# A change to a kernel

A Trainium2 kernel in Tile for eight cores. Each change is traced through the code before it is run; then its result is given, and at the end why.

## The inputs

From the reference program:

~~~python
D_MODEL = 2048
BATCH = 1
SEQ = 128
DEPTH = 1
DEC_BATCH = 1
DEC_SEQ = 256
PAST_LEN = 128
GRID_W = 64
HEAD_DIM = 128
W_A = D_MODEL // 4
W_B = D_MODEL // 4
W_C = D_MODEL // 4
W_D = D_MODEL // 4
N_HEADS_A = W_A // HEAD_DIM
N_HEADS_B = W_B // HEAD_DIM
N_GROUPS_D = 4
GROUP_D = W_D // N_GROUPS_D
POOL_WINDOWS = (2, 4, 8, 16)
CHUNK_A = 64
CHUNK_B = 128
CONV_W = 3
D_FF = 5632
EPS = 1e-6
SPLIT_SIZES = (W_A,) * 5 + (W_B,) * 2 + (W_C,) * 3 + (W_D,)
D_IN = sum(SPLIT_SIZES)
SPLIT_POINTS = [int(v) for v in np.cumsum(SPLIT_SIZES)[:-1]]
kernel_name = 'hymba_style_diffusion_hgrn2_sgu_conv_pool_step'
_first_inputs = setup_float32
_narrow_inputs = setup_float32
~~~

The reference program's inputs, by name, type and shape, before any split over the cores:

~~~text
x_prompt: bfloat16 [1, 128, 2048]
x_sample: bfloat16 [1, 256, 2048]
c: bfloat16 [1, 2048]
state_hgrn: bfloat16 [1, 1, 2, 4, 128, 128]
c_ctx: bfloat16 [2048]
w_ada: bfloat16 [1, 2048, 12288]
b_ada: bfloat16 [1, 12288]
norm_mix: bfloat16 [1, 2048]
norm_ffn: bfloat16 [1, 2048]
w_in: bfloat16 [1, 2048, 5632]
lb_logits: bfloat16 [1, 2, 512]
hgrn_norm: bfloat16 [1, 512]
sgu_norm: bfloat16 [1, 512]
w_sgu: bfloat16 [1, 4, 128, 128]
b_sgu: bfloat16 [1, 4, 128]
w_conv_c: bfloat16 [1, 3, 512]
w_pool: bfloat16 [1, 4, 128, 128]
pool_scale: bfloat16 [1, 512]
w_out: bfloat16 [1, 2048, 2048]
w_up: bfloat16 [1, 2048, 11264]
w_conv_ffn: bfloat16 [1, 3, 11264]
w_down: bfloat16 [1, 5632, 2048]
norm_final: bfloat16 [2048]
~~~

## The kernel

This version passes the check below.

~~~python
import numpy as np
import ml_dtypes
import concourse.bass as bass
import concourse.tile as tile
from concourse import mybir
BF = mybir.dt.bfloat16
F32 = mybir.dt.float32
U8 = mybir.dt.uint8
AF = mybir.ActivationFunctionType
OP = mybir.AluOpType
AX = mybir.AxisListType
EPS = 1e-6
GROUPS = [list(range(8))]
def input_shard_spec():
    return {}
def _pos_table():
    q = 512
    freq = np.exp(-np.log(10000.0) * np.arange(q, dtype=np.float32) / q).astype(np.float32)
    r = np.arange(4, dtype=np.float32)[:, None] * freq[None]
    c = np.arange(64, dtype=np.float32)[:, None] * freq[None]
    ra = np.concatenate([np.sin(r), np.cos(r)], -1)
    ca = np.concatenate([np.sin(c), np.cos(c)], -1)
    ta = ra.T.reshape(8, 128, 4).transpose(1, 0, 2).reshape(128, 32)
    tb = ca.T.reshape(8, 128, 64).transpose(1, 0, 2).reshape(128, 512)
    return np.concatenate([ta, tb], 1).astype(ml_dtypes.bfloat16)
def _band(T, w):
    m = np.zeros((T, T), np.float32)
    for t in range(T):
        lo, hi = max(t - w // 2, 0), min(t + w // 2, T)
        m[t, lo:hi] = 1.0 / (hi - lo)
        m[t, t] -= 1.0
    return m.T
def _band_table():
    out = np.zeros((4, 128, 640), np.float32)
    for g, w in enumerate((2, 4, 8, 16)):
        out[g, :, :128] = _band(128, w)
        b = _band(256, w)
        out[g, :, 128:384] = b[:128]
        out[g, :, 384:640] = b[128:]
    return out.reshape(512, 640).astype(ml_dtypes.bfloat16)
LEVELS = (1, 2, 4, 8, 16, 32, 64)
def _mask_table():
    i = np.arange(128)
    out = np.zeros((128, 7, 128), np.uint8)
    for n, m in enumerate(LEVELS):
        same = (i[:, None] // (2 * m)) == (i[None, :] // (2 * m))
        other = (i[:, None] // m) != (i[None, :] // m)
        out[:, n, :] = (same & other)
    return out.reshape(128, 7 * 128)
def view(t, off, dims):
    a = t[:]
    return bass.AP(a.tensor, a.offset + off, [list(a.ap[0])] + [list(d) for d in dims])
def kernel(tc, ins, outs):
    nc = tc.nc
    V, S, G, T = nc.vector, nc.scalar, nc.gpsimd, nc.tensor
    posd = nc.inline_tensor(_pos_table(), name="pos_tab")
    bandd = nc.inline_tensor(_band_table(), name="band_tab")
    maskd = nc.inline_tensor(_mask_table(), name="mask_tab")
    identd = nc.inline_tensor(np.eye(128, dtype=np.float32).astype(ml_dtypes.bfloat16), name="ident_tab")
    wq = []
    hold = []
    def wload(out, in_, eng=None):
        i = (eng or nc.sync).dma_start(out, in_)
        if hold:
            tc.add_manual_dep(i.ins, hold.pop().ins.name,
                              mybir.DependencyInfo(mybir.DependencyClass.Sync, mybir.DependencyReason.DATA),
                              reason="hold")
        if len(wq) >= 4:
            tc.add_manual_dep(i.ins, wq[-4].ins.name,
                              mybir.DependencyInfo(mybir.DependencyClass.Sync, mybir.DependencyReason.DATA),
                              reason="pace")
        wq.append(i)
        return i
    import contextlib
    es = contextlib.ExitStack()
    with es:
        pers = es.enter_context(tc.tile_pool(name="pers", bufs=1))
        psb = es.enter_context(tc.tile_pool(name="psb", bufs=5, space=bass.MemoryType.PSUM))
        pst = es.enter_context(tc.tile_pool(name="pst", bufs=3, space=bass.MemoryType.PSUM))
        def big():
            return psb.tile([128, 512], F32, name="big")
        def sml():
            return pst.tile([128, 512], F32, name="sml")
        def bigb():
            return psb.tile([128, 1024], BF, name="bigb", tag="big")
        def smlb():
            return pst.tile([128, 1024], BF, name="smlb", tag="sml")
        ET = mybir.EngineType
        man = tc.manual_schedule(engines={ET.PE, ET.DVE, ET.Activation, ET.SP, ET.Pool})
        man.__enter__()
        warm = pers.tile([128, 512], BF, name="warm")
        V.memset(warm[:], 0.0)
        scr = pers.tile([128, 2], F32, name="scr")
        V.memset(scr[:], 0.0)
        ident = pers.tile([128, 128], BF, name="ident")
        nc.sync.dma_start(ident[:], identd[:])
        vp = pers.tile([32, 128], BF, name="vp")
        vb = pers.tile([8, 256], BF, name="vb")
        vw = pers.tile([3, 2, 704], BF, name="vw")
        vwc = pers.tile([3, 2, 64], BF, name="vwc")
        vh = pers.tile([6, 128], BF, name="vh")
        def table(fn):
            S.activation(scr[:, 1:2], scr[:, 0:1], fn)
        early_cm = tc.tile_pool(name="early", bufs=1)
        early = early_cm.__enter__()
        xna = early.tile([128, 3, 2048], BF, name="xna", tag="xh")
        xn = [xna[:, i, :] for i in range(3)]
        sq = nc.scalar.dma_start
        gq = nc.gpsimd.dma_start
        wload(xn[1], ins["x_sample"][0, 0:128, :])
        wload(xn[2], ins["x_sample"][0, 128:256, :])
        wload(xn[0], ins["x_prompt"][0])
        post = early.tile([128, 544], BF, name="post")
        sq(post[:], posd[:])
        sq(vp[0:16, :], ins["c_ctx"][:].rearrange("(k p) -> k p", p=128))
        sq(vp[16:32, :], ins["c"][0].rearrange("(k p) -> k p", p=128))
        table(AF.Silu)
        pid = nc.partition_id()
        role = pid % 2
        hd = pid // 2
        wps0 = big()
        def heat(n):
            for _ in range(n):
                T.matmul(wps0[:], warm[:, 0:128], warm[:])
        heat(7)
        e1 = early.tile([128, 8, 8], F32, name="e1")
        cc1 = tc.collective(replica_groups=GROUPS, shared_outs=[e1[:]], sems=1)
        cc = cc1.__enter__()
        ones = pers.tile([128, 128], BF, name="ones")
        G.memset(ones[:], 1.0)
        ones32 = pers.tile([128, 128], F32, name="ones32")
        G.memset(ones32[:], 1.0)
        mhalf = pers.tile([128, 3], F32, name="mhalf")
        G.memset(mhalf[:], -0.5)
        gq(vb[0:6, :], ins["b_ada"][0].rearrange("(m c) -> m c", m=6)[:, bass.ds(pid * 256, 256)])
        gq(vb[6:7, :], ins["norm_mix"][0:1, bass.ds(pid * 256, 256)])
        gq(vb[7:8, :], ins["norm_ffn"][0:1, bass.ds(pid * 256, 256)])
        wada = ins["w_ada"][0].rearrange("(k p) (m c) -> p k m c", p=128, m=6)
        wa1 = early.tile([128, 16, 2, 256], BF, name="wa1")
        for m in (1, 0):
            for g in range(4):
                wload(wa1[:, g * 4:(g + 1) * 4, m, :], wada[:, g * 4:(g + 1) * 4, m, bass.ds(pid * 256, 256)])
        win = early.tile([128, 16, 6, 128], BF, name="win")
        winv = ins["w_in"][0].rearrange("(k p) c -> p k c", p=128)
        CA = [2, 3, 0, 1, 10, 4]
        CB = [6, 8, 9, 5, 7, 10]
        coff = [role * ((b - a) * 512) + hd * 128 + a * 512 if b >= a else hd * 128 + a * 512 - role * ((a - b) * 512)
                for a, b in zip(CA, CB)]
        for j in range(2):
            wload(win[:, 0:4, j, :], winv[:, 0:4, bass.ds(coff[j], 128)])
        def rsqrt3(ssq, n, name, pool, dt=F32):
            t = pool.tile([128, 3], F32, name=name + "_t")
            V.tensor_scalar(t[:], ssq, 1.0 / n, EPS, OP.mult, OP.add)
            r = pool.tile([128, 3], dt, name=name + "_r")
            G.tensor_tensor(r[:], t[:], mhalf[:], OP.pow)
            return r
        xT = early.tile([128, 16, 384], BF, name="xT", tag="xTm")
        posx = early.tile([128, 2, 8, 2, 64], BF, name="posx", tag="posx")
        for c in range(2):
            V.tensor_copy(posx[:, c], view(post, c * 2, [[4, 8], [1, 2], [0, 64]]))
        id32 = pers.tile([128, 128], F32, name="id32")
        V.tensor_copy(id32[:], ident[:])
        gram = big()
        def flip(c):
            for g in range(2):
                ps = bigb() if c != 1 else smlb()
                for k in range(8):
                    T.transpose(ps[:, k * 128:(k + 1) * 128], xn[c][:, (g * 8 + k) * 128:(g * 8 + k + 1) * 128], ident[:])
                dst = xT[:, g * 8:(g + 1) * 8, c * 128:(c + 1) * 128]
                if c == 0:
                    cp = S.copy if g == 0 else V.tensor_copy
                    cp(dst, ps[:].rearrange("p (k t) -> p k t", k=8))
                else:
                    o4 = dst.rearrange("p k (r t) -> p k r t", r=2)
                    i4 = ps[:].rearrange("p (k r t) -> p k r t", k=8, r=2)
                    if g == 0:
                        pa = posx[:, c - 1]
                    else:
                        pa = view(post, 32, [[64, 8], [0, 2], [1, 64]])
                    V.tensor_tensor(o4, i4, pa, OP.add)
        def squares(c):
            for k in range(16):
                sl = xT[:, k, c * 128:(c + 1) * 128]
                T.matmul(gram[:, c * 128:(c + 1) * 128], sl, sl, start=(k == 0), stop=(k == 15))
        flip(1)
        flip(2)
        squares(1)
        flip(0)
        squares(2)
        vps = smlb()
        T.transpose(vps[:, 0:32], vp[:, :], ident[0:32, 0:32])
        for j in range(2):
            T.transpose(vps[:, 32 + j * 8:40 + j * 8], vb[:, j * 128:(j + 1) * 128], ident[0:8, 0:8])
        vpT = pers.tile([128, 48], F32, name="vpT")
        V.tensor_copy(vpT[:], vps[:, 0:48])
        vbT = vpT[:, 32:48].rearrange("p (j m) -> p m j", j=2)
        cvT = pers.tile([128, 32], BF, name="cvT")
        S.activation(cvT[:], vpT[:, 0:32], AF.Silu)
        cvk = cvT[:].rearrange("p (v k) -> p k v", v=2)
        squares(0)
        gd = early.tile([128, 3, 128], F32, name="gd", tag="gd")
        V.tensor_tensor(gd[:], gram[:, 0:384].rearrange("p (c t) -> p c t", c=3),
                        id32[:].unsqueeze(1).to_broadcast([128, 3, 128]), OP.mult)
        ssq1 = early.tile([128, 3], F32, name="ssq1")
        V.reduce_sum(ssq1[:], gd[:], axis=AX.X)
        r1 = rsqrt3(ssq1[:], 2048.0, "r1", early, BF)
        mp = sml()
        def gemv1(m, g):
            for k in range(g * 4, g * 4 + 4):
                for j in range(2):
                    mj = m * 2 + j
                    T.matmul(mp[:, mj * 2:mj * 2 + 2], wa1[:, k, m, j * 128:(j + 1) * 128], cvk[:, k, :],
                             start=(m == 1 and k == 0 and j == 0), stop=(m == 0 and k == 15 and j == 1))
        for g in range(4):
            gemv1(1, g)
        for g in range(2):
            gemv1(0, g)
        rps = big()
        for c in range(3):
            T.matmul(rps[:, c * 128:(c + 1) * 128], r1[:, c:c + 1].to_broadcast([128, 128]), ident[:])
        for g in range(2, 4):
            gemv1(0, g)
        heat(8)
        rb1 = early.tile([128, 384], BF, name="rb1")
        S.copy(rb1[:], rps[:, 0:384])
        hT = early.tile([128, 16, 384], BF, name="hT", tag="xh")
        def norm_h(g):
            V.tensor_tensor(hT[:, g * 4:(g + 1) * 4, :], xT[:, g * 4:(g + 1) * 4, :],
                            rb1[:].unsqueeze(1).to_broadcast([128, 4, 384]), OP.mult)
        norm_h(0)
        pay1 = early.tile([128, 2, 2, 2], F32, name="pay1")
        V.tensor_tensor(pay1[:], mp[:, 0:8].rearrange("p (m j v) -> p m j v", m=2, v=2),
                        vbT[:, 0:2, :].unsqueeze(3).to_broadcast([128, 2, 2, 2]), OP.add)
        ipay = V.scalar_tensor_tensor(pay1[:, 1], pay1[:, 1], 1.0,
                                      vbT[:, 6, :].unsqueeze(2).to_broadcast([128, 2, 2]), OP.add, OP.mult)
        for g in range(1, 4):
            norm_h(g)
        cc.remote_dma_broadcast_einops(e1[:], pay1[:].rearrange("p m j v -> p (m j v)"), remote_sem=cc.sems[0],
                                       repeat="R p f -> S p R f")
        gq(vh[0:1, :], ins["hgrn_norm"][0:1, bass.ds(hd * 128, 128)])
        gq(vh[1:2, :], ins["sgu_norm"][0:1, bass.ds(hd * 128, 128)])
        gq(vh[2:3, :], ins["pool_scale"][0:1, bass.ds(hd * 128, 128)])
        gq(vh[3:6, :], ins["w_conv_c"][0, :, bass.ds(hd * 128, 128)])
        wcf = ins["w_conv_ffn"][0].rearrange("t (m c) -> t m c", m=2)
        gq(vw[:], wcf[:, :, bass.ds(pid * 704, 704)])
        gq(vwc[:], wcf[:, :, bass.ds(pid * 704 + 640, 64)])
        cc.wait_inc(cc.sems[0], 16, acquire=[e1[:]])
        cc1.__exit__(None, None, None)
        xown = pers.tile([128, 2, 384], BF, name="xown")
        hold.append(ipay)
        for g in range(1, 4):
            for j in range(2):
                wload(win[:, g * 4:(g + 1) * 4, j, :], winv[:, g * 4:(g + 1) * 4, bass.ds(coff[j], 128)])
        for j in range(2, 6):
            for g in range(4):
                wload(win[:, g * 4:(g + 1) * 4, j, :], winv[:, g * 4:(g + 1) * 4, bass.ds(coff[j], 128)])
        maskt = early.tile([128, 7, 128], U8, name="maskt")
        gq(maskt[:], maskd[:].rearrange("p (l s) -> p l s", l=7))
        wpool = early.tile([128, 128], BF, name="wpool")
        gq(wpool[:], ins["w_pool"][0].rearrange("g c o -> (g c) o")[bass.ds(hd * 128, 128), :])
        wsgu = early.tile([128, 128], BF, name="wsgu")
        gq(wsgu[:], ins["w_sgu"][0].rearrange("g c o -> (g c) o")[bass.ds(hd * 128, 128), :])
        bsg = early.tile([128, 128], BF, name="bsg")
        gq(bsg[:], ins["b_sgu"][0, bass.ds(hd, 1), :].to_broadcast([128, 128]))
        band = early.tile([128, 640], BF, name="band")
        gq(band[:], bandd[bass.ds(hd * 128, 128), :])
        s0 = early.tile([128, 2, 128], BF, name="s0")
        gq(s0[:], ins["state_hgrn"][0, 0].rearrange("d h k v -> (h k) d v")[bass.ds(hd * 128, 128), :, :])
        nfb = pers.tile([128, 256], BF, name="nfb")
        gq(nfb[:], ins["norm_final"][bass.ds(pid * 256, 256)].unsqueeze(0).to_broadcast([128, 256]))
        wout = pers.tile([128, 16, 256], BF, name="wout")
        woutv = ins["w_out"][0].rearrange("(k p) c -> p k c", p=128)
        for g in range(4):
            wload(wout[:, g * 4:(g + 1) * 4, :], woutv[:, g * 4:(g + 1) * 4, bass.ds(pid * 256, 256)])
        wa2 = early.tile([128, 16, 4, 256], BF, name="wa2")
        for m in range(3):
            for g in range(4):
                wload(wa2[:, g * 4:(g + 1) * 4, m, :], wada[:, g * 4:(g + 1) * 4, m + 2, bass.ds(pid * 256, 256)])
        wupv = ins["w_up"][0].rearrange("(k p) c -> p k c", p=128)
        wup = {}
        for first, n in ((0, 1), (1, 2), (3, 2)):
            for m in (1, 0):
                wt = pers.tile([128, 16, n * 128], BF, name=f"wup{m}_{first}")
                for q in range(n):
                    wup[m * 5 + first + q] = (wt, q)
                for g in range(2 * n):
                    kk = 16 // (2 * n)
                    wload(wt[:, g * kk:(g + 1) * kk, :],
                          wupv[:, g * kk:(g + 1) * kk, bass.ds(pid * 704 + m * 5632 + first * 128, n * 128)])
            if first == 0:
                for g in range(4):
                    wload(wa2[:, g * 4:(g + 1) * 4, 3, :], wada[:, g * 4:(g + 1) * 4, 5, bass.ds(pid * 256, 256)])
        wupc = pers.tile([128, 16, 2, 64], BF, name="wupc")
        for m in range(2):
            for g in range(2):
                wload(wupc[:, g * 8:(g + 1) * 8, m, :], wupv[:, g * 8:(g + 1) * 8, bass.ds(pid * 704 + m * 5632 + 640, 64)])
        KB = early.tile([128, 8, 2, 384], BF, name="KB", tag="xTm")
        QB = early.tile([128, 2, 2, 384], BF, name="QB", tag="posx")
        k0 = early.tile([128, 384], BF, name="k0")
        q0 = early.tile([128, 384], BF, name="q0")
        Fm = [early.tile([128, 2, 384 // m], F32, name=f"F{m}") for m in LEVELS + (128,)]
        vg = early.tile([128, 384], BF, name="vg")
        ccs = early.tile([128, 384], F32, name="ccs")
        pc = early.tile([128, 387], F32, name="pc")
        V.memset(pc[:], 0.0)
        nop = pers.tile([128, 2], F32, name="nop")
        st = early.tile([128, 4], F32, name="st")
        V.memset(st[:], 0.0)
        e2 = early.tile([128, 8, 4], F32, name="e2")
        mine = early.tile([128, 2, 384], BF, name="mine")
        stout = pers.tile([128, 2, 128], BF, name="stout")
        G.tensor_copy(xown[:], xT[:, bass.ds(pid * 2, 2), :])
        G.memset(stout[:], 0.0)
        zb = [big() for _ in range(2)]
        def modulate():
            for k in range(16):
                R, j = k // 2, k % 2
                S.activation(hT[:, k, 0:128], hT[:, k, 0:128], AF.Identity, bias=e1[:, R, j * 2:j * 2 + 1],
                             scale=e1[:, R, 4 + j * 2:5 + j * 2])
                V.tensor_scalar(hT[:, k, 128:384], hT[:, k, 128:384], e1[:, R, 5 + j * 2:6 + j * 2],
                                e1[:, R, 1 + j * 2:2 + j * 2], OP.mult, OP.add)
            for k in range(16):
                for j in range(2):
                    T.matmul(zb[j][:, 0:384], win[:, k, j, :], hT[:, k, :], start=(k == 0), stop=(k == 15))
        def blk(j, k, z):
            T.matmul(z[:, 0:384], win[:, k, j, :], hT[:, k, :], start=(k == 0), stop=(k == 15))
        def block(j):
            z = big()
            for k in range(16):
                blk(j, k, z)
            return z[:, 0:384]
        def sel(t, off, m):
            return view(t, off, [[2 * m, 384 // (2 * m)], [384 + m, 2], [1, m]])
        def unsel(t, off, m):
            return view(t, off + m, [[2 * m, 384 // (2 * m)], [384 - m, 2], [1, m]])
        modulate()
        with tc.If(role == 0) as cmp:
            table(AF.Sigmoid)
            for d in range(2):
                S.activation(Fm[0][:, d, :], zb[d][:, 0:384], AF.Sigmoid)
            for d in range(2):
                S.activation(KB[:, 0, d, :], zb[d][:, 0:384], AF.Sigmoid, scale=-1.0)
            def kstep(E, n):
                m = LEVELS[n]
                E.tensor_tensor(sel(KB, (n + 1) * 768, m), sel(KB, n * 768, m),
                                view(Fm[n], 1, [[2, 192 // m], [384 // m - 1, 2], [0, m]]), OP.mult)
                E.tensor_copy(unsel(KB, (n + 1) * 768, m), unsel(KB, n * 768, m))
            for n in range(7):
                f4 = Fm[n][:].rearrange("p d (b h) -> p d b h", h=2)
                V.tensor_tensor(Fm[n + 1][:], f4[:, :, :, 0], f4[:, :, :, 1], OP.mult)
                if n == 0:
                    kstep(V, 0)
            kstep(V, 1)
            kstep(V, 2)
            for n in range(3, 7):
                kstep(G, n)
            V.tensor_tensor(k0[:], KB[:, 0, 0, :], KB[:, 0, 1, :], OP.add)
        with cmp.Else():
            table(AF.Gelu_apprx_tanh)
            S.activation(vg[:], zb[0][:, 0:384], AF.Gelu_apprx_tanh)
            S.copy(ccs[:], zb[1][:, 0:384])
            vsq = early.tile([128, 384], BF, name="vsq")
            V.tensor_tensor(vsq[:], vg[:], vg[:], OP.mult)
            sp = sml()
            for c in range(3):
                T.matmul(sp[:, c:c + 1], vsq[:, c * 128:(c + 1) * 128], ones[:, 0:1])
            V.tensor_copy(st[:, 0:3], sp[:, 0:3])
        with tc.collective(replica_groups=GROUPS, shared_outs=[e2[:]], sems=1) as cc:
            cc.remote_dma_broadcast_einops(e2[:], st[:], remote_sem=cc.sems[0], repeat="R p f -> S p R f")
            cc.wait_inc(cc.sems[0], 16, acquire=[e2[:]])
        vqT = pers.tile([128, 56], F32, name="vqT")
        def columns():
            vqs = smlb()
            for i in range(10):
                T.transpose(vqs[:, 4 * i:4 * i + 3], vw[:, i // 5, (i % 5) * 128:(i % 5 + 1) * 128], ident[0:3, 0:3])
            T.transpose(vqs[:, 40:43], vwc[:].rearrange("t m c -> t (m c)"), ident[0:3, 0:3])
            T.transpose(vqs[:, 48:54], vh[:, :], ident[0:6, 0:6])
            V.tensor_copy(vqT[:, 0:44].rearrange("p (i t) -> p i t", t=4)[:, :, 0:3],
                          vqs[:, 0:44].rearrange("p (i t) -> p i t", t=4)[:, :, 0:3])
            V.tensor_copy(vqT[:, 48:54], vqs[:, 48:54])
        with tc.If(role == 0) as cmp:
            table(AF.Sigmoid)
            zq = block(2)
            V.tensor_tensor(QB[:, 0, 1, :], zq, Fm[0][:, 0, :], OP.mult)
            V.tensor_tensor(QB[:, 0, 0, :], zq, Fm[0][:, 1, :], OP.mult)
            S.copy(q0[:], zq)
            AT = early.tile([128, 3, 128], BF, name="AT")
            sd = sml()
            for c in range(3):
                T.matmul(sd[:, c * 128:(c + 1) * 128], k0[:, c * 128:(c + 1) * 128], q0[:, c * 128:(c + 1) * 128])
            V.tensor_tensor(AT[:], sd[:, 0:384].rearrange("p (c t) -> p c t", c=3),
                            ident[:].unsqueeze(1).to_broadcast([128, 3, 128]), OP.mult)
            zi, zd, zg = big(), big(), big()
            todo = [(j, k, z) for j, z in ((3, zi), (4, zd), (5, zg)) for k in range(16)]
            Vn = early.tile([128, 3, 128], BF, name="Vn")
            iT = early.tile([128, 384], BF, name="iT")
            dT = early.tile([128, 384], BF, name="dT")
            yN = early.tile([128, 3, 128], BF, name="yN")
            sgm = early.tile([128, 384], F32, name="sgm")
            gsg = early.tile([128, 384], F32, name="gsg")
            def fill(cnt):
                for _ in range(cnt):
                    if not todo:
                        return
                    j, k, z = todo.pop(0)
                    blk(j, k, z)
                    if k == 15 and j == 3:
                        S.copy(iT[:], zi[:, 0:384])
                    if k == 3 and j == 4:
                        vps2 = smlb()
                        for c in range(3):
                            T.transpose(vps2[:, c * 128:(c + 1) * 128], iT[:, c * 128:(c + 1) * 128], ident[:])
                        S.copy(Vn[:], vps2[:, 0:384].rearrange("p (c t) -> p c t", c=3))
                    if k == 15 and j == 4:
                        S.copy(dT[:], zd[:, 0:384])
                    if k == 3 and j == 5:
                        yp = sml()
                        for c in range(3):
                            T.matmul(yp[:, c * 128:(c + 1) * 128], dT[:, c * 128:(c + 1) * 128], wpool[:])
                        S.copy(yN[:], yp[:, 0:384].rearrange("p (c t) -> p c t", c=3))
                    if k == 7 and j == 5:
                        dp = sml()
                        T.matmul(dp[:, 0:128], yN[:, 0, :], band[:, 0:128])
                        T.matmul(dp[:, 128:384], yN[:, 1, :], band[:, 128:384], start=True, stop=False)
                        T.matmul(dp[:, 128:384], yN[:, 2, :], band[:, 384:640], start=False, stop=True)
                        S.activation(mine[:, 0, :], dp[:, 0:384], AF.Copy, scale=vqT[:, 50:51])
                    if k == 15 and j == 5:
                        S.activation(sgm[:], zg[:, 0:384], AF.Sigmoid)
                        V.scalar_tensor_tensor(gsg[:], zg[:, 0:384], vqT[:, 48:49], sgm[:], OP.mult, OP.mult)
            def merge(n, sp):
                m = LEVELS[n]
                s3 = sp[:, 0:384].rearrange("p (c t) -> p c t", c=3)
                if m <= 16:
                    V.copy_predicated(AT[:], maskt[:, n, :].unsqueeze(1).to_broadcast([128, 3, 128]), s3)
                else:
                    for b in range(0, 128, 2 * m):
                        S.copy(AT[b:b + m, :, b + m:b + 2 * m], s3[b:b + m, :, b + m:b + 2 * m])
                        S.copy(AT[b + m:b + 2 * m, :, b:b + m], s3[b + m:b + 2 * m, :, b:b + m])
            columns()
            last = None
            for n, m in enumerate(LEVELS):
                nb = 128 // (2 * m)
                sp = sml()
                cur, nxt = (n % 2) * 768, ((n + 1) % 2) * 768
                for c in range(3):
                    for h in (1, 0):
                        T.matmul(view(sp, c * 128 + h * m, [[2 * m, nb], [1, m]]), KB[:, n, 1 - h, c * 128:(c + 1) * 128],
                                 view(QB, cur + h * 384 + c * 128 + h * m, [[2 * m, nb], [1, m]]))
                V.tensor_tensor(sel(QB, nxt, m), sel(QB, cur, m),
                                view(Fm[n], 384 // m + 1, [[2, 192 // m], [-384 // m - 1, 2], [0, m]]), OP.mult)
                S.copy(unsel(QB, nxt, m), unsel(QB, cur, m))
                if last is not None:
                    merge(*last)
                last = (n, sp)
                fill(5)
            merge(*last)
            QL = QB[:, 1]
            qf2 = early.tile([128, 128], BF, name="qf2")
            qb2 = early.tile([128, 128], BF, name="qb2")
            V.tensor_scalar(qf2[:], QL[:, 1, 256:384], Fm[7][:, 0, 1:2], None, OP.mult)
            V.tensor_scalar(qb2[:], QL[:, 0, 128:256], Fm[7][:, 1, 2:3], None, OP.mult)
            sx = sml()
            T.matmul(sx[:, 0:128], KB[:, 7, 0, 128:256], QL[:, 1, 256:384])
            T.matmul(sx[:, 128:256], KB[:, 7, 1, 256:384], QL[:, 0, 128:256])
            ATx = early.tile([128, 2, 128], BF, name="ATx")
            S.copy(ATx[:], sx[:, 0:256].rearrange("p (c t) -> p c t", c=2))
            ks = smlb()
            T.transpose(ks[:, 0:128], KB[:, 7, 0, 0:128], ident[:])
            T.transpose(ks[:, 128:256], KB[:, 7, 1, 0:128], ident[:])
            fill(4)
            O = big()
            T.matmul(O[:, 0:128], Vn[:, 0, :], AT[:, 0, :])
            T.matmul(O[:, 128:256], Vn[:, 1, :], AT[:, 1, :], start=True, stop=False)
            T.matmul(O[:, 128:256], Vn[:, 2, :], ATx[:, 1, :], start=False, stop=False)
            T.matmul(O[:, 128:256], s0[:, 0, :], QL[:, 1, 128:256], start=False, stop=False)
            T.matmul(O[:, 128:256], s0[:, 1, :], qb2[:], start=False, stop=True)
            T.matmul(O[:, 256:384], Vn[:, 2, :], AT[:, 2, :], start=True, stop=False)
            T.matmul(O[:, 256:384], Vn[:, 1, :], ATx[:, 0, :], start=False, stop=False)
            T.matmul(O[:, 256:384], s0[:, 0, :], qf2[:], start=False, stop=False)
            T.matmul(O[:, 256:384], s0[:, 1, :], QL[:, 0, 256:384], start=False, stop=True)
            osq = early.tile([128, 384], BF, name="osq")
            S.activation(osq[:], O[:, 0:384], AF.Square)
            fill(3)
            so3 = sml()
            for c in range(3):
                T.matmul(so3[:, c:c + 1], osq[:, c * 128:(c + 1) * 128], ones[:, 0:1])
            ro = rsqrt3(so3[:, 0:3], 128.0, "ro", early, BF)
            fill(16)
            rop = sml()
            for c in range(3):
                T.matmul(rop[:, c * 128:(c + 1) * 128], ro[:, c:c + 1].to_broadcast([128, 128]), ident[:])
            on = early.tile([128, 384], F32, name="on", tag="gd")
            V.tensor_tensor(on[:], O[:, 0:384], gsg[:], OP.mult)
            V.tensor_tensor(mine[:, 1, :], on[:], rop[:, 0:384], OP.mult)
            kN = early.tile([128, 2, 128], BF, name="kN")
            S.copy(kN[:], ks[:, 0:256].rearrange("p (c t) -> p c t", c=2))
            sps = sml()
            T.matmul(sps[:, 0:128], kN[:, 0, :], Vn[:, 0, :])
            T.matmul(sps[:, 128:256], kN[:, 1, :], Vn[:, 0, :])
            S.copy(stout[:], sps[:, 0:256].rearrange("p (c t) -> p c t", c=2))
        with cmp.Else():
            table(AF.Gelu_apprx_tanh)
            zh = block(2)
            V.tensor_tensor(pc[:, 1:129], ccs[:, 0:128], zh[:, 0:128], OP.mult)
            V.tensor_tensor(pc[:, 130:386], ccs[:, 128:384], zh[:, 128:384], OP.mult)
            columns()
            c1 = early.tile([128, 385], F32, name="c1")
            S.activation(c1[:], pc[:, 1:386], AF.Copy, scale=vqT[:, 52:53])
            V.scalar_tensor_tensor(c1[:], pc[:, 0:385], vqT[:, 51:52], c1[:], OP.mult, OP.add)
            V.scalar_tensor_tensor(c1[:], pc[:, 2:387], vqT[:, 53:54], c1[:], OP.mult, OP.add)
            wps = smlb()
            T.transpose(wps[:, 0:128], wsgu[:], ident[:])
            for c in range(3):
                T.transpose(wps[:, 128 + c * 128:256 + c * 128], vg[:, c * 128:(c + 1) * 128], ident[:])
            wsT = early.tile([128, 128], BF, name="wsT")
            V.tensor_copy(wsT[:], wps[:, 0:128])
            zu = block(3)
            ug = early.tile([128, 384], F32, name="ug")
            S.activation(ug[:], zu, AF.Gelu_apprx_tanh)
            zc = block(4)
            V.tensor_tensor(mine[:, 0, 0:128], c1[:, 0:128], zc[:, 0:128], OP.mult)
            V.tensor_tensor(mine[:, 0, 128:384], c1[:, 129:385], zc[:, 128:384], OP.mult)
            ssv = early.tile([128, 3], F32, name="ssv")
            V.reduce_sum(ssv[:], view(e2, 4, [[1, 3], [8, 4]]), axis=AX.X)
            rv = rsqrt3(ssv[:], 512.0, "rv", early)
            vN = early.tile([128, 3, 128], BF, name="vN")
            for c in range(3):
                V.tensor_scalar(vN[:, c, :], wps[:, 128 + c * 128:256 + c * 128], rv[:, c:c + 1], None, OP.mult)
            mx = sml()
            for c in range(3):
                T.matmul(mx[:, c * 128:(c + 1) * 128], vN[:, c, :], wsT[:])
            t1 = early.tile([128, 3, 128], F32, name="t1")
            V.scalar_tensor_tensor(t1[:], mx[:, 0:384].rearrange("p (c t) -> p c t", c=3), vqT[:, 49:50],
                                   bsg[:].unsqueeze(1).to_broadcast([128, 3, 128]), OP.mult, OP.add)
            V.tensor_tensor(mine[:, 1, :], t1[:].rearrange("p c t -> p (c t)"), ug[:], OP.mult)
        mo = early.tile([128, 2, 8, 384], BF, name="mo", tag="xTm")
        with tc.collective(replica_groups=GROUPS, shared_outs=[mo[:, 0], mo[:, 1]], sems=2) as cc:
            for i in range(2):
                cc.remote_dma_broadcast_einops(mo[:, i], mine[:, i, :], remote_sem=cc.sems[i], repeat="R p f -> S p R f")
            for i in range(2):
                cc.wait_inc(cc.sems[i], 16, acquire=[mo[:, i]])
                G.memset(nop[:], 0.0)
        def gemv2(ps, m, g, first, last):
            for k in range(g * 4, g * 4 + 4):
                for j in range(2):
                    mj = m * 2 + j
                    T.matmul(ps[:, mj * 2:mj * 2 + 2], wa2[:, k, m, j * 128:(j + 1) * 128], cvk[:, k, :],
                             start=(first and k == 0 and j == 0), stop=(last and k == 15 and j == 1))
        mp2 = sml()
        for m in range(3):
            for g in range(4):
                gemv2(mp2, m, g, m == 0, m == 2)
        md = pers.tile([128, 3, 2, 2], F32, name="md")
        V.tensor_tensor(md[:], mp2[:, 0:12].rearrange("p (m j v) -> p m j v", m=3, v=2),
                        vbT[:, 2:5, :].unsqueeze(3).to_broadcast([128, 3, 2, 2]), OP.add)
        a2 = pers.tile([128, 2, 2], F32, name="a2")
        V.scalar_tensor_tensor(a2[:], md[:, 2], 1.0, vbT[:, 7, :].unsqueeze(2).to_broadcast([128, 2, 2]),
                               OP.add, OP.mult)
        x1 = pers.tile([128, 2, 384], F32, name="x1")
        pay2f = [pers.tile([128, 193], F32, name="pay2a"), pers.tile([128, 196], F32, name="pay2b")]
        x1q = pers.tile([128, 2, 384], BF, name="x1q")
        order = [(0, R) for R in range(8)] + [(1, R) for R in range(8)]
        m2s = [big(), big()]
        for half in (order[:8], order[8:]):
            for j in range(2):
                for i, R in half:
                    kt = ((12, 8), (0, 4))[i][R % 2] + R // 2
                    T.matmul(m2s[j][:, 0:384], wout[:, kt, j * 128:(j + 1) * 128], mo[:, i, R, :],
                             start=((i, R) == order[0]), stop=((i, R) == order[-1]))
        for j in range(2):
            m2 = m2s[j]
            pay2 = pay2f[j][:].bitcast(BF)
            for v, (lo, hi) in enumerate(((0, 128), (128, 384))):
                V.scalar_tensor_tensor(x1[:, j, lo:hi], m2[:, lo:hi], md[:, 0, j, v:v + 1], xown[:, j, lo:hi],
                                       OP.mult, OP.add)
                S.activation(pay2[:, lo:hi], x1[:, j, lo:hi], AF.Copy, scale=a2[:, j, v:v + 1])
            V.tensor_copy(pay2[:, 384:386], md[:, 1, j, :])
            V.tensor_tensor(x1q[:, j, :], x1[:, j, :], x1[:, j, :], OP.mult)
        sp1 = sml()
        for c in range(3):
            for j in range(2):
                T.matmul(sp1[:, c:c + 1], x1q[:, j, c * 128:(c + 1) * 128], ones[:, 0:1], start=(j == 0), stop=(j == 1))
        V.tensor_copy(pay2f[1][:, 193:196], sp1[:, 0:3])
        mp3 = sml()
        for g in range(4):
            gemv2(mp3, 3, g, True, True)
        g2 = pers.tile([128, 2, 2], F32, name="g2")
        V.tensor_tensor(g2[:], mp3[:, 12:16].rearrange("p (j v) -> p j v", v=2),
                        vbT[:, 5, :].unsqueeze(2).to_broadcast([128, 2, 2]), OP.add)
        dgg = early.tile([128, 2, 2, 128], BF, name="dgg")
        for v in range(2):
            for j in range(2):
                V.tensor_scalar(dgg[:, v, j, :], ident[:], g2[:, j, v:v + 1], None, OP.mult)
        gps = sml()
        T.matmul(gps[:], ones[:], dgg[:].rearrange("p v j c -> p (v j c)"))
        g2b = pers.tile([128, 2, 256], F32, name="g2b")
        S.copy(g2b[:], gps[:].rearrange("p (v c) -> p v c", v=2))
        early_cm.__exit__(None, None, None)
        late = es.enter_context(tc.tile_pool(name="late", bufs=1, reuse_waits="tile"))
        wdn = late.tile([128, 5, 8, 256], BF, name="wdn")
        wdn5 = late.tile([64, 8, 256], BF, name="wdn5")
        wdv = ins["w_down"][0].rearrange("(r f) c -> r f c", r=8)
        for R in range(8):
            wload(wdn[:, :, R, :], wdv[R, 0:640, bass.ds(pid * 256, 256)].rearrange("(i p) c -> p i c", p=128))
        wload(wdn5[:], wdv[:, 640:704, bass.ds(pid * 256, 256)].rearrange("r p c -> p r c"))
        e3f = [late.tile([128, 8, 193], F32, name="e3a"), late.tile([128, 8, 196], F32, name="e3b")]
        e3 = [e3f[0][:].bitcast(BF), e3f[1][:].bitcast(BF)]
        with tc.collective(replica_groups=GROUPS, shared_outs=[e3f[0][:], e3f[1][:]], sems=2) as cc:
            for j in range(2):
                cc.remote_dma_broadcast_einops(e3f[j][:], pay2f[j][:], remote_sem=cc.sems[j], repeat="R p f -> S p R f")
            for j in range(2):
                cc.wait_inc(cc.sems[j], 16, acquire=[e3f[j][:]])
                G.memset(nop[:], 0.0)
        man.__exit__(None, None, None)
        x1n = late.tile([128, 3, 256], F32, name="x1n")
        for c in range(3):
            ps = sml()
            for j in range(2):
                T.transpose(ps[:, j * 128:(j + 1) * 128], x1[:, j, c * 128:(c + 1) * 128], id32[:])
            S.copy(x1n[:, c, :], ps[:, 0:256])
        ssq2 = pers.tile([128, 3], F32, name="ssq2")
        V.reduce_sum(ssq2[:], e3f[1][:, :, 193:196].rearrange("p r c -> p c r"), axis=AX.X)
        r2 = rsqrt3(ssq2[:], 2048.0, "r2", pers)
        dg2 = late.tile([128, 3, 128], F32, name="dg2")
        for c in range(3):
            V.tensor_scalar(dg2[:, c, :], id32[:], r2[:, c:c + 1], None, OP.mult)
        rps2 = sml()
        T.matmul(rps2[:, 0:384], ones32[:], dg2[:].rearrange("p c t -> p (c t)"))
        rb2 = late.tile([128, 384], F32, name="rb2")
        S.copy(rb2[:], rps2[:, 0:384])
        def tap(t, i):
            return vqT[:, 4 * i + t:4 * i + t + 1]
        wsum = pers.tile([128, 11], F32, name="wsum")
        V.reduce_sum(wsum[:], vqT[:, 0:44].rearrange("p (i t) -> p i t", t=4)[:, :, 0:3], axis=AX.X)
        work = es.enter_context(tc.tile_pool(name="work", bufs=2, reuse_waits="tile"))
        eact = late.tile([128, 5, 8, 384], BF, name="eact")
        eact5 = late.tile([64, 8, 384], BF, name="eact5")
        ups = {}
        def up_half(i, z, j):
            for R in range(8):
                k = R * 2 + j
                if i < 10:
                    wt, q = wup[i]
                    w = wt[:, k, q * 128:(q + 1) * 128]
                else:
                    w = wupc[:, k, :, :].rearrange("p m c -> p (m c)")
                T.matmul(z[:, 0:386], w, e3[j][:, R, 0:386], start=(k == 0), stop=(k == 15))
        def up_begin(i):
            ups[i] = big()
            up_half(i, ups[i], 0)
        def up_tile(i):
            u = work.tile([128, 388], F32, name="u", bufs=3)
            z = ups.pop(i)
            up_half(i, z, 1)
            V.tensor_tensor(u[:, 1:129], z[:, 0:128], rb2[:, 0:128], OP.mult)
            V.tensor_tensor(u[:, 131:387], z[:, 128:384], rb2[:, 128:384], OP.mult)
            V.tensor_scalar(view(u, 0, [[129, 2]]), z[:, 384:385].to_broadcast([128, 2]), -1.0, None, OP.mult)
            V.tensor_scalar(view(u, 130, [[257, 2]]), z[:, 385:386].to_broadcast([128, 2]), -1.0, None, OP.mult)
            cb = work.tile([128, 2], F32, name="cb", bufs=4)
            V.tensor_scalar(cb[:], z[:, 384:386], wsum[:, i:i + 1], None, OP.mult)
            t = work.tile([128, 386], F32, name="t", bufs=4)
            S.activation(t[:], u[:, 1:387], AF.Copy, scale=tap(1, i))
            V.scalar_tensor_tensor(t[:], u[:, 0:386], tap(0, i), t[:], OP.mult, OP.add)
            V.scalar_tensor_tensor(t[:], u[:, 2:388], tap(2, i), t[:], OP.mult, OP.add)
            return t, cb
        acts = [late.tile([128, 384], BF, name=f"act{i}") for i in range(5)] + [late.tile([64, 384], BF, name="act5")]
        SEG = ((0, 128, 0, 0), (128, 384, 130, 1))
        with tc.collective(replica_groups=GROUPS, shared_outs=[eact[:, i] for i in range(5)] + [eact5[:]], sems=6) as cc:
            up_begin(5)
            up_begin(0)
            for i in range(5):
                if i:
                    up_begin(5 + i)
                tg, cg = up_tile(5 + i)
                sgt = work.tile([128, 384], F32, name="sgt")
                for lo, hi, o, v in SEG:
                    S.activation(sgt[:, lo:hi], tg[:, o:o + hi - lo], AF.Silu, bias=cg[:, v:v + 1])
                if i:
                    up_begin(i)
                tv, cv = up_tile(i)
                for lo, hi, o, v in SEG:
                    V.scalar_tensor_tensor(acts[i][:, lo:hi], tv[:, o:o + hi - lo], cv[:, v:v + 1], sgt[:, lo:hi],
                                           OP.add, OP.mult)
                cc.remote_dma_broadcast_einops(eact[:, i], acts[i][:], remote_sem=cc.sems[i], repeat="R p f -> S p R f")
            up_begin(10)
            tz, cz = up_tile(10)
            sgt = work.tile([128, 384], F32, name="sgt")
            for lo, hi, o, v in SEG:
                S.activation(sgt[0:64, lo:hi], tz[64:128, o:o + hi - lo], AF.Silu, bias=cz[64:128, v:v + 1])
            for lo, hi, o, v in SEG:
                V.scalar_tensor_tensor(acts[5][:, lo:hi], tz[0:64, o:o + hi - lo], cz[0:64, v:v + 1], sgt[0:64, lo:hi],
                                       OP.add, OP.mult)
            cc.remote_dma_broadcast_einops(eact5[:], acts[5][:], remote_sem=cc.sems[5], repeat="R p f -> S p R f")
            for i in range(5):
                cc.wait_inc(cc.sems[i], 16, acquire=[eact[:, i]])
            cc.wait_inc(cc.sems[5], 16, acquire=[eact5[:]])
        fin = [late.tile([128, 8, 129], F32, name=f"fin{c}") for c in range(3)]
        est = late.tile([128, 8, 256], BF, name="est")
        outv = [outs[0][0], outs[1][0, 0:128, :], outs[1][0, 128:256, :]]
        def finish(c, cc):
            cc.wait_inc(cc.sems[c], 16, acquire=[fin[c][:]])
            sm = work.tile([128, 1], F32, name="sm")
            V.reduce_sum(sm[:], fin[c][:, :, 128], axis=AX.X)
            tt = work.tile([128, 1], F32, name="tt")
            V.tensor_scalar(tt[:], sm[:], 1.0 / 2048.0, EPS, OP.mult, OP.add)
            rr = work.tile([128, 1], F32, name="rr")
            G.tensor_tensor(rr[:], tt[:], mhalf[:, 0:1], OP.pow)
            yo = work.tile([128, 8, 256], BF, name="yo")
            for hf in range(2):
                V.tensor_scalar(yo[:, hf * 4:(hf + 1) * 4, :], fin[c][:, hf * 4:(hf + 1) * 4, 0:128].bitcast(BF), rr[:], None, OP.mult)
                nc.sync.dma_start(outv[c][:, hf * 1024:(hf + 1) * 1024],
                                  yo[:, hf * 4:(hf + 1) * 4, :].rearrange("p r c -> p (r c)"))
        so = outs[2][0, 0].rearrange("d h k v -> k h d v")
        with tc.collective(replica_groups=GROUPS, shared_outs=[f[:] for f in fin] + [est[:]], sems=4) as cc:
            cc.remote_dma_broadcast_einops(est[:], stout[:].rearrange("p d v -> p (d v)"), remote_sem=cc.sems[3],
                                           repeat="R p f -> S p R f")
            cc.wait_inc(cc.sems[3], 16, acquire=[est[:]])
            for h in range(4):
                nc.sync.dma_start(so[:, h], est[:, 2 * h, :].rearrange("p (d v) -> p d v", d=2))
            for c in range(3):
                y = big()
                sl = slice(c * 128, (c + 1) * 128)
                for i in range(5):
                    for R in range(8):
                        T.matmul(y[:, 0:256], eact[:, i, R, sl], wdn[:, i, R, :], start=(i == 0 and R == 0), stop=False)
                for R in range(8):
                    T.matmul(y[:, 0:256], eact5[:, R, sl], wdn5[:, R, :], start=False, stop=(R == 7))
                x2 = work.tile([128, 256], F32, name="x2")
                V.tensor_tensor(x2[:], y[:, 0:256], g2b[:, min(c, 1), :], OP.mult)
                V.tensor_tensor(x2[:], x2[:], x1n[:, c, :], OP.add)
                pf = work.tile([128, 129], F32, name="pf")
                V.tensor_tensor(pf[:, 0:128].bitcast(BF), x2[:], nfb[:], OP.mult)
                jk = work.tile([128, 256], F32, name="jk")
                S.activation(jk[:], x2[:], AF.Square, accum_out=pf[:, 128:129])
                cc.remote_dma_broadcast_einops(fin[c][:], pf[:], remote_sem=cc.sems[c], repeat="R p f -> S p R f")
                if c:
                    finish(c - 1, cc)
            finish(2, cc)
~~~

## The check

Each version is built for the chip and then run in the instruction-level simulator with its race detector on. The run must end, and the outputs must be finite and agree with the reference within bounds. A version can fail by a data race, a semaphore race, a deadlock, NaN or inf, wrong values, a read of memory that it has not written, or a refusal by the build. The simulator fills memory that was never written with NaN and refuses most reads of bytes that still belong to an earlier tile. Tile gives a tile its slot at its first write; tiles of one tag take their slots in the order in which the code first writes them, while other ready work may be reordered; a deadlock over slots is found when the kernel is built. The race detector takes semaphore waits and drains, with what follows from them, as order. Queue order serves between TensorE's matmuls and transposes, except in the row-tile case below; on another engine it does not order a compute instruction's write after an earlier compute instruction's read, whatever the distance. It also counts as data races, when nothing orders them, two engines on one PSUM bank and 32-partition quadrant, reads included; two matmuls from different row tiles of one tiling mode into one bank and quadrant; and two Pool instructions in which different Q7 cores both read or both write the same 16 partitions, the cores being counted from each operand's start partition. A wait on an engine's compute instruction covers its earlier compute instructions. Most reads of SBUF or PSUM bytes last written under another tensor's name are refused, padding included.

## Change 1, to the kernel above

~~~diff
--- before.py
+++ after.py
@@ -118,10 +118,10 @@
         pid = nc.partition_id()
         role = pid % 2
         hd = pid // 2
-        wps0 = big()
         def heat(n):
+            ps = big()
             for _ in range(n):
-                T.matmul(wps0[:], warm[:, 0:128], warm[:])
+                T.matmul(ps[:], warm[:, 0:128], warm[:])
         heat(7)
         e1 = early.tile([128, 8, 8], F32, name="e1")
         cc1 = tc.collective(replica_groups=GROUPS, shared_outs=[e1[:]], sems=1)
@@ -278,22 +278,24 @@
                 wload(wa2[:, g * 4:(g + 1) * 4, m, :], wada[:, g * 4:(g + 1) * 4, m + 2, bass.ds(pid * 256, 256)])
         wupv = ins["w_up"][0].rearrange("(k p) c -> p k c", p=128)
         wup = {}
+        wupt = {}
         for first, n in ((0, 1), (1, 2), (3, 2)):
             for m in (1, 0):
                 wt = pers.tile([128, 16, n * 128], BF, name=f"wup{m}_{first}")
+                wupt[first, m] = wt
                 for q in range(n):
                     wup[m * 5 + first + q] = (wt, q)
-                for g in range(2 * n):
-                    kk = 16 // (2 * n)
-                    wload(wt[:, g * kk:(g + 1) * kk, :],
-                          wupv[:, g * kk:(g + 1) * kk, bass.ds(pid * 704 + m * 5632 + first * 128, n * 128)])
-            if first == 0:
+        wupc = pers.tile([128, 16, 2, 64], BF, name="wupc")
+        def load_up(first, n):
+            for m in (1, 0):
+                wt = wupt[first, m]
                 for g in range(4):
-                    wload(wa2[:, g * 4:(g + 1) * 4, 3, :], wada[:, g * 4:(g + 1) * 4, 5, bass.ds(pid * 256, 256)])
-        wupc = pers.tile([128, 16, 2, 64], BF, name="wupc")
-        for m in range(2):
-            for g in range(2):
-                wload(wupc[:, g * 8:(g + 1) * 8, m, :], wupv[:, g * 8:(g + 1) * 8, bass.ds(pid * 704 + m * 5632 + 640, 64)])
+                    wload(wt[:, g * 4:(g + 1) * 4, :],
+                          wupv[:, g * 4:(g + 1) * 4, bass.ds(pid * 704 + m * 5632 + first * 128, n * 128)])
+        load_up(0, 1)
+        for g in range(4):
+            wload(wa2[:, g * 4:(g + 1) * 4, 3, :], wada[:, g * 4:(g + 1) * 4, 5, bass.ds(pid * 256, 256)])
+        load_up(1, 2)
         KB = early.tile([128, 8, 2, 384], BF, name="KB", tag="xTm")
         QB = early.tile([128, 2, 2, 384], BF, name="QB", tag="posx")
         k0 = early.tile([128, 384], BF, name="k0")
@@ -303,7 +305,6 @@
         ccs = early.tile([128, 384], F32, name="ccs")
         pc = early.tile([128, 387], F32, name="pc")
         V.memset(pc[:], 0.0)
-        nop = pers.tile([128, 2], F32, name="nop")
         st = early.tile([128, 4], F32, name="st")
         V.memset(st[:], 0.0)
         e2 = early.tile([128, 8, 4], F32, name="e2")
@@ -351,8 +352,7 @@
                 if n == 0:
                     kstep(V, 0)
             kstep(V, 1)
-            kstep(V, 2)
-            for n in range(3, 7):
+            for n in range(2, 7):
                 kstep(G, n)
             V.tensor_tensor(k0[:], KB[:, 0, 0, :], KB[:, 0, 1, :], OP.add)
         with cmp.Else():
@@ -539,7 +539,6 @@
                 cc.remote_dma_broadcast_einops(mo[:, i], mine[:, i, :], remote_sem=cc.sems[i], repeat="R p f -> S p R f")
             for i in range(2):
                 cc.wait_inc(cc.sems[i], 16, acquire=[mo[:, i]])
-                G.memset(nop[:], 0.0)
         def gemv2(ps, m, g, first, last):
             for k in range(g * 4, g * 4 + 4):
                 for j in range(2):
@@ -556,6 +555,7 @@
         a2 = pers.tile([128, 2, 2], F32, name="a2")
         V.scalar_tensor_tensor(a2[:], md[:, 2], 1.0, vbT[:, 7, :].unsqueeze(2).to_broadcast([128, 2, 2]),
                                OP.add, OP.mult)
+        heat(14)
         x1 = pers.tile([128, 2, 384], F32, name="x1")
         pay2f = [pers.tile([128, 193], F32, name="pay2a"), pers.tile([128, 196], F32, name="pay2b")]
         x1q = pers.tile([128, 2, 384], BF, name="x1q")
@@ -580,7 +580,7 @@
         for c in range(3):
             for j in range(2):
                 T.matmul(sp1[:, c:c + 1], x1q[:, j, c * 128:(c + 1) * 128], ones[:, 0:1], start=(j == 0), stop=(j == 1))
-        V.tensor_copy(pay2f[1][:, 193:196], sp1[:, 0:3])
+        ipay2 = V.tensor_copy(pay2f[1][:, 193:196], sp1[:, 0:3])
         mp3 = sml()
         for g in range(4):
             gemv2(mp3, 3, g, True, True)
@@ -595,6 +595,11 @@
         T.matmul(gps[:], ones[:], dgg[:].rearrange("p v j c -> p (v j c)"))
         g2b = pers.tile([128, 2, 256], F32, name="g2b")
         S.copy(g2b[:], gps[:].rearrange("p (v c) -> p v c", v=2))
+        hold.append(ipay2)
+        load_up(3, 2)
+        for m in range(2):
+            for g in range(2):
+                wload(wupc[:, g * 8:(g + 1) * 8, m, :], wupv[:, g * 8:(g + 1) * 8, bass.ds(pid * 704 + m * 5632 + 640, 64)])
         early_cm.__exit__(None, None, None)
         late = es.enter_context(tc.tile_pool(name="late", bufs=1, reuse_waits="tile"))
         wdn = late.tile([128, 5, 8, 256], BF, name="wdn")
@@ -610,24 +615,23 @@
                 cc.remote_dma_broadcast_einops(e3f[j][:], pay2f[j][:], remote_sem=cc.sems[j], repeat="R p f -> S p R f")
             for j in range(2):
                 cc.wait_inc(cc.sems[j], 16, acquire=[e3f[j][:]])
-                G.memset(nop[:], 0.0)
-        man.__exit__(None, None, None)
         x1n = late.tile([128, 3, 256], F32, name="x1n")
         for c in range(3):
             ps = sml()
             for j in range(2):
                 T.transpose(ps[:, j * 128:(j + 1) * 128], x1[:, j, c * 128:(c + 1) * 128], id32[:])
             S.copy(x1n[:, c, :], ps[:, 0:256])
+        heat(8)
+        man.__exit__(None, None, None)
         ssq2 = pers.tile([128, 3], F32, name="ssq2")
         V.reduce_sum(ssq2[:], e3f[1][:, :, 193:196].rearrange("p r c -> p c r"), axis=AX.X)
-        r2 = rsqrt3(ssq2[:], 2048.0, "r2", pers)
-        dg2 = late.tile([128, 3, 128], F32, name="dg2")
-        for c in range(3):
-            V.tensor_scalar(dg2[:, c, :], id32[:], r2[:, c:c + 1], None, OP.mult)
-        rps2 = sml()
-        T.matmul(rps2[:, 0:384], ones32[:], dg2[:].rearrange("p c t -> p (c t)"))
+        r2 = rsqrt3(ssq2[:], 2048.0, "r2", pers, BF)
         rb2 = late.tile([128, 384], F32, name="rb2")
-        S.copy(rb2[:], rps2[:, 0:384])
+        def row_scale():
+            rps2 = sml()
+            for c in range(3):
+                T.matmul(rps2[:, c * 128:(c + 1) * 128], r2[:, c:c + 1].to_broadcast([128, 128]), ident[:])
+            S.copy(rb2[:], rps2[:, 0:384])
         def tap(t, i):
             return vqT[:, 4 * i + t:4 * i + t + 1]
         wsum = pers.tile([128, 11], F32, name="wsum")
@@ -648,10 +652,11 @@
         def up_begin(i):
             ups[i] = big()
             up_half(i, ups[i], 0)
-        def up_tile(i):
+        def up_tile(i, second=True):
             u = work.tile([128, 388], F32, name="u", bufs=3)
             z = ups.pop(i)
-            up_half(i, z, 1)
+            if second:
+                up_half(i, z, 1)
             V.tensor_tensor(u[:, 1:129], z[:, 0:128], rb2[:, 0:128], OP.mult)
             V.tensor_tensor(u[:, 131:387], z[:, 128:384], rb2[:, 128:384], OP.mult)
             V.tensor_scalar(view(u, 0, [[129, 2]]), z[:, 384:385].to_broadcast([128, 2]), -1.0, None, OP.mult)
@@ -666,12 +671,16 @@
         acts = [late.tile([128, 384], BF, name=f"act{i}") for i in range(5)] + [late.tile([64, 384], BF, name="act5")]
         SEG = ((0, 128, 0, 0), (128, 384, 130, 1))
         with tc.collective(replica_groups=GROUPS, shared_outs=[eact[:, i] for i in range(5)] + [eact5[:]], sems=6) as cc:
-            up_begin(5)
-            up_begin(0)
+            table(AF.Silu)
+            with tc.manual_schedule(engines={ET.PE, ET.Activation}):
+                up_begin(5)
+                up_begin(0)
+                up_half(5, ups[5], 1)
+                row_scale()
             for i in range(5):
                 if i:
                     up_begin(5 + i)
-                tg, cg = up_tile(5 + i)
+                tg, cg = up_tile(5 + i, i > 0)
                 sgt = work.tile([128, 384], F32, name="sgt")
                 for lo, hi, o, v in SEG:
                     S.activation(sgt[:, lo:hi], tg[:, o:o + hi - lo], AF.Silu, bias=cg[:, v:v + 1])
~~~

### Trace

1. Hunks in order.
   - `heat` takes its own `ps = big()` per call (tag `big`, 5 banks) in place of one `wps0`.
   - The `wup` tiles are created first. `load_up` issues four 4-row loads per tile. `load_up(3, 2)` and the `wupc` loads leave this place.
   - `nop` and its two `G.memset` lines go (hunks 3, 5, 9).
   - `kstep` for n=2 moves from Vector to Pool (KB levels 2 and 3, `Fm[2]`).
   - `heat(14)` is added before `m2s`.
   - `ipay2` names the copy into `pay2f[1][:, 193:196]`. After `g2b`, `hold.append(ipay2)` precedes `load_up(3, 2)` and the `wupc` loads.
   - `x1n` moves inside the manual schedule, and a `heat(8)` is added there. `r2` becomes bf16, `dg2` goes, and `row_scale` builds `rb2`.
   - `up_tile` gets `second`. A nested manual block on PE and Activation issues `up_begin(5)`, `up_begin(0)`, `up_half(5, ups[5], 1)` and `row_scale()`, after a `table(AF.Silu)`.

2. `heat` and bank slots. Does any `big` wait on a slot that only later work frees? First uses in written order: heat(7), two for `flip(2)`, `gram`, two for `flip(0)` (`flip(1)` uses `smlb`), `rps`, heat(8), two `zb`.
   - Heat(7), `gram` and `flip(2)` hold four. The first `flip(0)` tile is the fifth; the second takes the bank of heat(7), whose last access is its seventh matmul, already earlier on PE.
   - `rps` takes a bank freed by the `V.tensor_tensor(o4, ...)` copy of `flip(2)`, which needs only PE work already issued.
   - Heat(8) takes the other `flip(2)` bank or a `flip(0)` bank, freed by copies that precede it. `rps` is freed by `S.copy(rb1[:], ...)`, which needs nothing after heat(8).
   - The old `wps0` held a bank through all of this, so pressure falls. No cycle.

3. `heat(14)`: the branch on `role == 0` uses `zq`, `zi`, `zd`, `zg`, `O`, five at most; `zq` is read by V and S early, and `zi` is released by `S.copy(iT[:], zi[:, 0:384])`. All readers precede heat(14). It then needs one bank and the two `m2s` two more. The late heat(8) follows `m2s`, whose readers are `V.scalar_tensor_tensor(x1...)`. The matmuls of one call write one whole bank from one full-array tile, default start, all on TensorE; queue order serves there. `warm` was filled by `V.memset(warm[:], 0.0)`. The contents are never read. Closed.

4. Weight loads. `load_up(0,1)`: g=0 covers k 0–3, g=3 covers k 12–15, columns `pid*704 + m*5632 + 0`, width 128, m=1 then m=0. `load_up(1,2)`: width 256 at +128. `load_up(3,2)`: width 256 at +384, ending at 640; `wupc` starts at 640, width 64. Every one of 704 columns and 16 rows is covered. `wup[m*5+first+q]` is filled before any use, so `wup[8]`, `wup[9]`, `wup[3]` and `wup[4]` point to tiles written later by `load_up(3, 2)` but before `up_half` in program order. Tile then gives the matmuls a dependency on those DMAs.

5. `hold`. Is the list empty before, and could the held DMA block something that `ipay2` needs? The first `hold.append(ipay)` was popped by the next `wload` (`win` g=1). Now the first load of `load_up(3, 2)` (m=1, g=0) pops `ipay2`. `ipay2` waits on `sp1`, `x1q`, `m2s`, `mo`, `wout` and md's `wa2` planes 0–2, all loaded ahead on the SP queue. `wa2` plane 3 is loaded before `load_up(1, 2)`. Only the rest of `load_up(3, 2)`, the `wupc`, `wdn` and `wdn5` loads and output DMAs follow on SP, and nothing ahead of `ipay2` reads them. The pace edge `wq[-4]` points backward. No cycle. The DMA destinations are `pers` tiles with one tag each, so no earlier user of those bytes has to be waited for.

6. Pool `kstep(G, 2)`: m=4. `sel(KB, 3*768, 4)` has dims [8,48],[388,2],[1,4]; highest element 47·8+388+3 = 767, inside a level of 768. The `Fm[2]` view starts at 1, dims [2,48],[95,2],[0,4]; its top is 1+94+95 = 190 of 192. For the second half it begins at 96, the even factor of d=1, the same mapping n=3 uses. Inputs are SBUF, bf16 and F32, so Pool's lack of PSUM access does not bite. Level 2 was written by `kstep(V, 1)` and `Fm[2]` by V; both precede, and Tile supplies the cross-engine waits.
   - Pool after Pool: the Trainium skill's GPSIMD page warns that consecutive Pool instructions are no barrier between cores. Every operand here starts at partition 0, so core k reads only what core k wrote, and Tile tracks the level-3 read after write besides.
   - V's next instruction writes `k0`, not KB levels 2–7. Closed.

7. Removed `nop`. Does anything take its order from the memsets? `acquire=[mo[:, i]]` and `acquire=[e3f[j][:]]` on `wait_inc` name the bytes that later readers depend on. The memsets wrote only `nop`, which nobody reads, and carried no increment written in the kernel. The waits themselves stay at 16 per semaphore. The `eact` collective's shape, `for i in range(5): cc.wait_inc(cc.sems[i], 16, ...)`, also needs no intervening instruction to state its acquisition. How the wait is lowered is not printed; the printed lines give the memset no ordering part.

8. `x1n` inside the manual schedule. `x1n` is a `late` tile over former `early` bytes, written first by `S.copy`. The last early users are `dgg` (read by the `gps` matmul), `mo` (read by `m2s`), `wa2` (read by `gemv2`), all ahead. Activation can only wait on those finished chains, none needing the e3 collective. PE's transposes read `x1` and `id32`, both F32 into an F32 `sml`. Three `sml` tiles rotate through three banks whose earlier users `sp1`, `mp3`, `gps` have readers ahead (`ipay2`, `g2`, `g2b`). Closed.

9. `r2` in bf16: `rsqrt3(..., BF)` writes `r2_r`, a Pool power from F32 to bf16, as an elementwise output. `T.matmul(rps2[:, c*128...], r2[:, c:c+1].to_broadcast([128,128]), ident[:])` gives out[m,n] = sum over p of r2[p]·ident[p,n] = r2[n]: the row scale broadcast on all partitions. Both operands are bf16. The old form gave the same with F32; bf16 rounding is at most about 0.2 to 0.4 percent, and `r1` and `ro` already carry that in a kernel whose activations are bf16. No accumulation is done in bf16. The three default-start matmuls use disjoint columns; a later start clears bits, not data, and nothing accumulates, so all survive.

10. Order of `rb2`: its tile is created before `row_scale`, written by `S.copy(rb2[:], rps2[:, 0:384])` inside the nested block, and first read in `up_tile(5, False)` afterwards. Written before read in program order.

11. Matmul groups. `up_begin(5)` runs k=0,2,…,14 with start at k=0; `up_begin(0)` uses another bank; `up_half(5, ups[5], 1)` runs k=1,…,15 with stop at 15. At i=0 `second` is `0 > 0`, False, so half 1 is not added twice. `up_tile(0)` adds its own half. At i=1, `up_begin(6)` then `up_tile(6, True)`; at i=4, tile 9; then `up_tile(10)` by default. Each sum has 16 terms once.

12. Could the nested PE order deadlock? PE needs `e3` j=0, then j=1, then `r2`. `r2` needs `ssq2` from `e3f[1]` on V and a Pool power, none needing PE work of this block. The `sml` for `rps2` reuses a bank released by `S.copy(x1n...)`, earlier on Activation. Live bigs are two, plus none held by heat(8). `table(AF.Silu)` reads `scr[:, 0:1]`, memset at the start. Closed.

13. Space: `nop` and `dg2` (1536 bytes) go, and no larger SBUF tile is added.

14. Weighing: no fault was found. The riskiest access is the late load into `wup0_3`/`wup1_3` and `wupc`, closed by the `wload` writes preceding every `up_half` that reads them; next is the nested manual block, closed by `r2` needing no PE work of it. The residual doubt is the unseen lowering of `wait_inc` without the memsets and of the nested schedule. The forecast is a pass.

Verdict before the run: it passes the check (chance of passing: 85 in 100).

### Result

The version passed the check.

## Why change 1 passed

A near version deadlocked:

~~~text
concourse.bass_interp.DeadlockException: Deadlock detected!
Tile big_630 (needed by I-618, BassTileConditionalBlock from kernel.py::381) is waiting for a slot of tag 'big' (without tag= or offset=, a tile's tag is its name) of pool 'psb' (bufs=5); only 1 of that tag's slots is held (by big_135), but this control-flow block can't start until as many are free as its body uses.
If the tiles on a line above must be live at the same time, raise bufs= for their tag or give some of them another tag.
Core 0, ins I-968, InstRemoteDMABroadcastHostgenTriggerAnt from kernel.py::537 deadlocked waiting for instruction I-618, BassTileConditionalBlock from kernel.py::381 to start in instruction I-968
[cut]
~~~

From that version to this one:

~~~diff
--- before.py
+++ after.py
@@ -119,8 +119,8 @@
         role = pid % 2
         hd = pid // 2
-        wps0 = big()
         def heat(n):
+            ps = big()
             for _ in range(n):
-                T.matmul(wps0[:], warm[:, 0:128], warm[:])
+                T.matmul(ps[:], warm[:, 0:128], warm[:])
         heat(7)
         e1 = early.tile([128, 8, 8], F32, name="e1")
~~~

The place that could most easily have broken is the count of free `big` banks at the `role` branches. Tag `big` of pool `psb` has `bufs=5`. A tile keeps its slot until its last access, and the message states the rule: the control-flow block "can't start until as many are free as its body uses".

In the near version `heat` wrote one shared `wps0 = big()`, while this change adds later calls, `heat(14)` and a `heat(8)` after the branches. The shared tile then stayed live across the block at `kernel.py::381`. The message says just one slot was held, by `big_135`, and that the block could not start; four free slots were therefore too few for it. `big_135` is `wps0`: every other `big` tile written before the block has its last access before it, and the only differing lines are these.

The role 0 arm names `zq`, `zi`, `zd`, `zg` and `O`, five tiles. The late `heat` comes after the block, so the slot could never be freed first.

Here `ps = big()` inside `heat` makes a fresh tile per call. Heat(7) and the early `heat(8)` end before the branch, so all five slots can be free. In the passing kernel before the change, `wps0` was safe because its last call, `heat(8)`, preceded the branches.

On a chip. No chip run of this version is shown, and a pass in the simulator leaves that open.

The trace in hindsight. Steps 2 and 3 reached the decisive point: a fresh `ps` per call, and a role 0 arm of "five at most". Step 3 did not say that the block needs its slots free before it starts, nor that one shared tile would break this.

Step 2's "The old `wps0` held a bank through all of this" is true up to the early `heat(8)`, where it ended.

Step 6's "V's next instruction writes `k0`, not KB levels 2–7" holds: the loop of `Fm[n + 1]` products and `kstep(V, 1)` come before the Pool steps, and the write of `k0` is the next Vector instruction. 

Step 7 left open how `wait_inc` is lowered. It executes nothing by default, and later accesses of the `acquire=` buffers wait, so the removed memsets ordered nothing needed. The pass settles the nested-schedule doubt.

To carry over. When a scratch PSUM tile gains later uses beyond an If block, check that it does not stay live across the block, since, as the message puts it, the block can't start until as many of the tag's slots are free as its body uses.
